# Ordering of DMA completions that share a semaphore: expert weight loads, expert output stores and final output stores, with marker increments placed after waits

A Trainium2 kernel in raw Bass, reviewed for correctness before it was run.

## The reference

~~~python
import math
import jax, jax.numpy as jnp
from jax import lax
import numpy as np
D_MODEL = 1024
BATCH = 1
SEQ = 2048
DEPTH = 1
CHUNK = 64
D_MIX = D_MODEL
HEAD_DIM = 64
NORM_EPS = 1e-6
RWKV_WIDTH = D_MIX // 2
RWKV_HEADS = RWKV_WIDTH // HEAD_DIM
DECAY_LORA = 32
ICLR_LORA = 32
GATE_LORA = 96
RWKV_COLS = 3 * RWKV_WIDTH + DECAY_LORA + ICLR_LORA + GATE_LORA
GN_EPS = 64e-5
ATT_WIDTH = D_MIX - RWKV_WIDTH
ATT_Q_HEADS = ATT_WIDTH // HEAD_DIM
ATT_KV_HEADS = 2
ATT_GROUP = ATT_Q_HEADS // ATT_KV_HEADS
WINDOW = 128
WINDOW_CHUNKS = WINDOW // CHUNK
KEY_BAND = WINDOW_CHUNKS * CHUNK
ATT_COLS = (ATT_Q_HEADS + 2 * ATT_KV_HEADS) * HEAD_DIM
IN_COLS = RWKV_COLS + ATT_COLS
REL_BUCKETS = 32
REL_MAX_DIST = 128
NEG_INF = -1e30
N_GROUPS = 4
EXPERTS_PER_GROUP = 8
N_EXPERTS = N_GROUPS * EXPERTS_PER_GROUP
TOP_K = 2
D_EXPERT = D_MODEL // 2
ROW_BLOCK = 128
kernel_name = "hybrid_rwkv7_swa_sink_hmoe_block"
def rms_norm(x, g):
    xf = x.astype(jnp.float32)
    y = xf * lax.rsqrt(jnp.mean(jnp.square(xf), axis=-1, keepdims=True) + NORM_EPS)
    return (y * g.astype(jnp.float32)).astype(x.dtype)
def modulate(h, shift, scale):
    return h * (1 + scale[:, None, :]) + shift[:, None, :]
def t5_bucket(rel):
    half = REL_BUCKETS // 2
    exact = half // 2
    bucket = jnp.where(rel > 0, half, 0)
    n = jnp.abs(rel)
    nf = jnp.maximum(n, 1).astype(jnp.float32)
    large = exact + (jnp.log(nf / exact) / math.log(REL_MAX_DIST / exact) * (half - exact)).astype(jnp.int32)
    large = jnp.minimum(large, half - 1)
    return bucket + jnp.where(n < exact, n, large)
def wkv7_scan(r, w, k, v, a, b):
    Bb, S, H, N = r.shape
    def step(state, inp):
        r_t, w_t, k_t, v_t, a_t, b_t = inp
        sa = jnp.einsum('bhvk,bhk->bhv', state, a_t)
        state = (state * w_t[:, :, None, :] + sa[..., None] * b_t[:, :, None, :]
                 + v_t[..., None] * k_t[:, :, None, :])
        y = jnp.einsum('bhvk,bhk->bhv', state, r_t)
        return state, y
    xs = (jnp.moveaxis(r, 1, 0), jnp.moveaxis(w, 1, 0), jnp.moveaxis(k, 1, 0),
          jnp.moveaxis(v, 1, 0), jnp.moveaxis(a, 1, 0), jnp.moveaxis(b, 1, 0))
    state0 = jnp.zeros((Bb, H, N, N), jnp.float32)
    _, ys = lax.scan(step, state0, xs)
    return jnp.moveaxis(ys, 0, 1)
def rwkv7_time_mix(feat, shift_mix, w0, w2, a0, a2, g2, k_k, k_a, r_k, ln_w, ln_b):
    Bb, S, _ = feat.shape
    H, N, C = RWKV_HEADS, HEAD_DIM, RWKV_WIDTH
    prev = jnp.pad(feat, ((0, 0), (1, 0), (0, 0)))[:, :S]
    feat = feat + (prev - feat) * shift_mix
    r, k, v, w_lo, a_lo, g_lo = jnp.split(
        feat, [C, 2 * C, 3 * C, 3 * C + DECAY_LORA, 3 * C + DECAY_LORA + ICLR_LORA], axis=-1)
    w = -jax.nn.softplus(-(w0 + jnp.tanh(w_lo) @ w2)) - 0.5
    decay = jnp.exp(-jnp.exp(w.astype(jnp.float32)))
    iclr = jax.nn.sigmoid(a0 + a_lo @ a2)
    gate = jax.nn.sigmoid(g_lo) @ g2
    def heads(t):
        return t.reshape(Bb, S, H, N).astype(jnp.float32)
    kk = heads(k * k_k)
    kk = kk / jnp.maximum(jnp.linalg.norm(kk, axis=-1, keepdims=True), 1e-12)
    k = k * (1 + (iclr - 1) * k_a)
    r_h, k_h, v_h, a_h = heads(r), heads(k), heads(v), heads(iclr)
    y = wkv7_scan(r_h, heads(decay), k_h, v_h, -kk, kk * a_h)
    mu = jnp.mean(y, axis=-1, keepdims=True)
    var = jnp.mean(jnp.square(y - mu), axis=-1, keepdims=True)
    y = (y - mu) * lax.rsqrt(var + GN_EPS) * ln_w.reshape(H, N).astype(jnp.float32) \
        + ln_b.reshape(H, N).astype(jnp.float32)
    y = y + jnp.sum(r_h * k_h * r_k.astype(jnp.float32), axis=-1, keepdims=True) * v_h
    return (y.reshape(Bb, S, C) * gate).astype(feat.dtype)
def swa_sink_attention(q, k, v, q_g, k_g, sinks, rel_bias):
    Bb, S = q.shape[0], q.shape[1]
    nC = S // CHUNK
    q = rms_norm(q, q_g).astype(jnp.float32)
    k = rms_norm(k, k_g).astype(jnp.float32)
    v = v.astype(jnp.float32)
    qc = q.reshape(Bb, nC, CHUNK, ATT_KV_HEADS, ATT_GROUP, HEAD_DIM)
    def band(t):
        tc = t.reshape(Bb, nC, CHUNK, ATT_KV_HEADS, HEAD_DIM)
        tp = jnp.pad(tc, ((0, 0), (WINDOW_CHUNKS - 1, 0), (0, 0), (0, 0), (0, 0)))
        return jnp.concatenate([tp[:, j:j + nC] for j in range(WINDOW_CHUNKS)], axis=2)
    kb, vb = band(k), band(v)
    logits = jnp.einsum('bcqhgd,bckhd->bhgcqk', qc, kb) * (HEAD_DIM ** -0.5)
    i = jnp.arange(CHUNK)[:, None]
    j = jnp.arange(KEY_BAND)[None, :]
    rel = j - (WINDOW_CHUNKS - 1) * CHUNK - i
    bias = rel_bias.astype(jnp.float32)[t5_bucket(rel)]
    bias = jnp.transpose(bias, (2, 0, 1)).reshape(ATT_KV_HEADS, ATT_GROUP, 1, CHUNK, KEY_BAND)
    c_idx = jnp.arange(nC)[:, None]
    valid = (c_idx - (WINDOW_CHUNKS - 1) + (jnp.arange(KEY_BAND) // CHUNK)[None, :]) >= 0
    logits = jnp.where(valid[:, None, :], logits + bias, NEG_INF)
    sink = jnp.broadcast_to(
        sinks.astype(jnp.float32).reshape(1, ATT_KV_HEADS, ATT_GROUP, 1, 1, 1),
        logits.shape[:-1] + (1,))
    probs = jax.nn.softmax(jnp.concatenate([logits, sink], axis=-1), axis=-1)[..., :KEY_BAND]
    out = jnp.einsum('bhgcqk,bckhd->bcqhgd', probs, vb)
    return out.reshape(Bb, S, ATT_WIDTH)
def hier_moe(h, grp_w, grp_b, exp_w, exp_b, w1, w3, w2):
    Bb, S, D = h.shape
    T = Bb * S
    ht = h.reshape(T, D)
    grp_logits = (ht @ grp_w + grp_b).astype(jnp.float32)
    grp = jnp.argmax(grp_logits, axis=-1)
    grp_gate = jnp.take_along_axis(jax.nn.softmax(grp_logits, axis=-1), grp[:, None], axis=-1)[:, 0]
    exp_logits = (ht @ exp_w + exp_b).astype(jnp.float32).reshape(T, N_GROUPS, EXPERTS_PER_GROUP)
    exp_logits = jnp.take_along_axis(exp_logits, grp[:, None, None], axis=1)[:, 0]
    top_val, top_idx = lax.top_k(exp_logits, TOP_K)
    top_w = jax.nn.softmax(top_val, axis=-1) * grp_gate[:, None]
    expert = grp[:, None] * EXPERTS_PER_GROUP + top_idx
    A = T * TOP_K
    e_flat = expert.reshape(A)
    tok_flat = jnp.repeat(jnp.arange(T, dtype=jnp.int32), TOP_K)
    w_flat = top_w.reshape(A)
    order = jnp.argsort(e_flat)
    e_sorted = e_flat[order]
    counts = jnp.bincount(e_flat, length=N_EXPERTS)
    padded = (counts + ROW_BLOCK - 1) // ROW_BLOCK * ROW_BLOCK
    pad_end = jnp.cumsum(padded)
    pad_start = pad_end - padded
    start = jnp.cumsum(counts) - counts
    dest = pad_start[e_sorted] + jnp.arange(A) - start[e_sorted]
    n_blocks = -(-(A + N_EXPERTS * (ROW_BLOCK - 1)) // ROW_BLOCK)
    R = n_blocks * ROW_BLOCK
    row_tok = jnp.full((R,), T, jnp.int32).at[dest].set(tok_flat[order])
    row_w = jnp.zeros((R,), jnp.float32).at[dest].set(w_flat[order])
    block_e = jnp.minimum(
        jnp.searchsorted(pad_end, jnp.arange(n_blocks) * ROW_BLOCK, side='right'), N_EXPERTS - 1)
    x_pad = jnp.concatenate([ht, jnp.zeros((1, D), ht.dtype)], axis=0)
    xb = x_pad[row_tok].reshape(n_blocks, ROW_BLOCK, D)
    def expert_block(args):
        xblk, e = args
        return (jax.nn.silu(xblk @ w1[e]) * (xblk @ w3[e])) @ w2[e]
    yb = lax.map(expert_block, (xb, block_e)).reshape(R, D)
    out = jnp.zeros((T + 1, D), h.dtype).at[row_tok].add((yb * row_w[:, None]).astype(h.dtype))
    return out[:T].reshape(Bb, S, D)
def setup_inputs(seed: int = 0) -> dict:
    key = jax.random.key(seed)
    ks = jax.random.split(key, 32)
    L, D, C = DEPTH, D_MODEL, RWKV_WIDTH
    nrm = jax.random.normal
    f32 = jnp.float32
    return {
        "x": nrm(ks[0], (BATCH, SEQ, D), f32),
        "c": nrm(ks[1], (BATCH, D), f32),
        "ada_w": nrm(ks[2], (L, D, 6 * D), f32) * D ** -0.5,
        "ada_b": nrm(ks[3], (L, 6 * D), f32) * 0.02,
        "norm1_g": 1.0 + 0.05 * nrm(ks[4], (L, D), f32),
        "w_in": nrm(ks[5], (L, D, IN_COLS), f32) * D ** -0.5,
        "rwkv_shift_mix": jax.random.uniform(ks[6], (L, RWKV_COLS), f32),
        "rwkv_w0": jax.random.uniform(ks[7], (L, C), f32, minval=-6.0, maxval=1.0),
        "rwkv_w2": nrm(ks[8], (L, DECAY_LORA, C), f32) * 0.1,
        "rwkv_a0": nrm(ks[9], (L, C), f32) * 0.1,
        "rwkv_a2": nrm(ks[10], (L, ICLR_LORA, C), f32) * 0.5 * ICLR_LORA ** -0.5,
        "rwkv_g2": nrm(ks[11], (L, GATE_LORA, C), f32) * GATE_LORA ** -0.5,
        "rwkv_k_k": 0.85 + 0.05 * nrm(ks[12], (L, C), f32),
        "rwkv_k_a": 1.0 + 0.05 * nrm(ks[13], (L, C), f32),
        "rwkv_r_k": 0.1 * nrm(ks[14], (L, RWKV_HEADS, HEAD_DIM), f32),
        "rwkv_ln_w": 1.0 + 0.05 * nrm(ks[15], (L, C), f32),
        "rwkv_ln_b": 0.01 * nrm(ks[16], (L, C), f32),
        "q_norm_g": 1.0 + 0.05 * nrm(ks[17], (L, HEAD_DIM), f32),
        "k_norm_g": 1.0 + 0.05 * nrm(ks[18], (L, HEAD_DIM), f32),
        "attn_sinks": 0.5 * nrm(ks[19], (L, ATT_Q_HEADS), f32),
        "rel_bias": 0.5 * nrm(ks[20], (REL_BUCKETS, ATT_Q_HEADS), f32),
        "w_out": nrm(ks[21], (L, D_MIX, D), f32) * D_MIX ** -0.5,
        "norm2_g": 1.0 + 0.05 * nrm(ks[22], (L, D), f32),
        "router_grp_w": nrm(ks[23], (L, D, N_GROUPS), f32) * D ** -0.5,
        "router_grp_b": 0.01 * nrm(ks[24], (L, N_GROUPS), f32),
        "router_exp_w": nrm(ks[25], (L, D, N_EXPERTS), f32) * D ** -0.5,
        "router_exp_b": 0.01 * nrm(ks[26], (L, N_EXPERTS), f32),
        "exp_w1": nrm(ks[27], (L, N_EXPERTS, D, D_EXPERT), f32) * D ** -0.5,
        "exp_w3": nrm(ks[28], (L, N_EXPERTS, D, D_EXPERT), f32) * D ** -0.5,
        "exp_w2": nrm(ks[29], (L, N_EXPERTS, D_EXPERT, D), f32) * D_EXPERT ** -0.5,
    }
def reference(x, c, ada_w, ada_b, norm1_g, w_in, rwkv_shift_mix, rwkv_w0, rwkv_w2, rwkv_a0,
              rwkv_a2, rwkv_g2, rwkv_k_k, rwkv_k_a, rwkv_r_k, rwkv_ln_w, rwkv_ln_b, q_norm_g,
              k_norm_g, attn_sinks, rel_bias, w_out, norm2_g, router_grp_w, router_grp_b,
              router_exp_w, router_exp_b, exp_w1, exp_w3, exp_w2):
    Bb, S, _ = x.shape
    q_end = RWKV_COLS + ATT_Q_HEADS * HEAD_DIM
    k_end = q_end + ATT_KV_HEADS * HEAD_DIM
    for l in range(DEPTH):
        mod = jax.nn.silu(c) @ ada_w[l] + ada_b[l]
        sh1, sc1, gt1, sh2, sc2, gt2 = jnp.split(mod, 6, axis=-1)
        h = modulate(rms_norm(x, norm1_g[l]), sh1, sc1)
        proj = h @ w_in[l]
        y_rwkv = rwkv7_time_mix(proj[..., :RWKV_COLS], rwkv_shift_mix[l], rwkv_w0[l],
                                rwkv_w2[l], rwkv_a0[l], rwkv_a2[l], rwkv_g2[l], rwkv_k_k[l],
                                rwkv_k_a[l], rwkv_r_k[l], rwkv_ln_w[l], rwkv_ln_b[l])
        q = proj[..., RWKV_COLS:q_end].reshape(Bb, S, ATT_Q_HEADS, HEAD_DIM)
        k = proj[..., q_end:k_end].reshape(Bb, S, ATT_KV_HEADS, HEAD_DIM)
        v = proj[..., k_end:].reshape(Bb, S, ATT_KV_HEADS, HEAD_DIM)
        y_att = swa_sink_attention(q, k, v, q_norm_g[l], k_norm_g[l], attn_sinks[l],
                                   rel_bias).astype(h.dtype)
        y = jnp.concatenate([y_rwkv.astype(h.dtype), y_att], axis=-1) @ w_out[l]
        x = x + gt1[:, None, :] * y
        h2 = modulate(rms_norm(x, norm2_g[l]), sh2, sc2)
        x = x + gt2[:, None, :] * hier_moe(h2, router_grp_w[l], router_grp_b[l], router_exp_w[l],
                                           router_exp_b[l], exp_w1[l], exp_w3[l], exp_w2[l])
    return x
_drawn_inputs = setup_inputs
def setup_inputs(seed=0):
    import zlib
    import numpy as np
    out = dict(_drawn_inputs(seed))
    spreads = {}
    factors = {'rwkv_a0': 2.852,
     'rwkv_ln_b': 17.936,
     'q_norm_g': 6.086,
     'k_norm_g': 5.202,
     'attn_sinks': 64.0,
     'router_grp_b': 15.307,
     'router_exp_b': 3.917,
     'rwkv_ln_w': 2.837}
    for name, (base, spread) in spreads.items():
        noise = np.random.default_rng([zlib.crc32(name.encode()), seed]).standard_normal(out[name].shape)
        drawn = base * np.exp(spread * noise) if base else spread * noise
        out[name] = __import__('jax').numpy.asarray(drawn.astype(out[name].dtype))
    for name, factor in factors.items():
        out[name] = (out[name] * factor).astype(out[name].dtype)
    return out
~~~

## The kernel before

This version failed with a semaphore race:

~~~text
SemaphoreRace: PE (I-9003) waits for semaphore $194 s_weights >= 192, which can be met by SP (I-8821) (incremented it to 160), SP (I-8822) (incremented it to 176), SP (I-8823) (incremented it to 192) and also by SP (I-8846) (incremented it to 208), SP (I-8847) (incremented it to 224), SP (I-8848) (incremented it to 240): on hardware the wait may pass after either.
~~~

Parts that the change does not touch are left out, as marked.

~~~python
from contextlib import ExitStack
import numpy as np
import concourse.bass as bass
from concourse import mybir
F32 = mybir.dt.float32
I32 = mybir.dt.int32
U32 = mybir.dt.uint32
ALU = mybir.AluOpType
ACT = mybir.ActivationFunctionType
AX = mybir.AxisListType
D = 1024
T = 2048
P = 128
NT = T // P
KD = D // P
CHUNK = 64
HD = 64
C = 512
H = C // HD
CC = C // P
LORA_WA = 64
LORA_G = 96
RW_COLS = 3 * C + LORA_WA + LORA_G
QH, KVH = 8, 2
IN_COLS = RW_COLS + (QH + 2 * KVH) * HD
NF = 3 * CC + 2
LAMBDA = float(np.exp(-0.5))
NEG = -1e30
KEYS = 192
NG, EG, NE, FE = 4, 8, 32, 512
NR = NG + NE
NB = (2 * T + NE * (P - 1)) // P + 1
LEVELS = (1, 2, 4, 8, 16, 32)
COLS = {}
# ... lines 35 to 39 left out
NCOLS = _at
ROWS = {}
# ... lines 42 to 45 left out
NROWS = _at
CONSTS = {}
_at = 0
for _n, _w in (("ident", P), ("scan", C), ("mmask", 4 * P), ("level", len(LEVELS) * P), ("headsel", 2),
               ("before", P), ("ones", P), ("iota_e", NE), ("group_e", NE), ("block_row", NB),
               ("token", NT), ("sel8", C)):
    CONSTS[_n] = (_at, _at + _w)
    _at += _w
NCONST = _at
PK = {}
# ... lines 56 to 60 left out
NPK = _at
def shape_constants():
# ... lines 63 to 68 left out
    put("scan", np.tile((np.arange(C) % CHUNK != 0)[None, :], (P, 1)))
# ... lines 70 to 77 left out
    put("iota_e", np.tile(np.arange(NE)[None], (P, 1)))
    put("group_e", np.tile(np.arange(NE)[None] // EG, (P, 1)))
    put("block_row", np.tile(P * np.arange(NB)[None], (P, 1)))
    put("token", np.arange(P)[:, None] + P * np.arange(NT)[None])
    ch = np.arange(C)
    put("sel8", (ch[None, :] // HD) == np.arange(8)[:, None])
# ... lines 84 to 95 left out
IN_GROUPS = {"r": ("A0", 0), "k": ("A1", 1), "v": ("A0", 2), "lora": ("A1", 3)}
class Sync:
    def __init__(self, nc, ctx):
        self.nc, self.ctx, self.sems = nc, ctx, {}
    def __getitem__(self, name):
        if name not in self.sems:
            self.sems[name] = self.ctx.enter_context(self.nc.semaphore("s_" + name))
        return self.sems[name]
    def wait(self, eng, name, value):
        if isinstance(value, int) and value <= 0:
            return
        eng.wait_ge(self[name], value)
class Banks:
    def __init__(self, sync, prefix, uses, nt, ahead=()):
        self.sync, self.prefix, self.uses, self.nt, self.ahead = sync, prefix, uses, nt, ahead
    def _nth(self, bank, use, t):
# ... lines 112 to 114 left out
        if use in early:
            return early.index(use) if isinstance(t, int) and t == 0 else len(early) + len(uses) * (t - 1) + at
        if isinstance(t, int) and t == self.nt - 1:
            at -= sum(u in early for u in uses[:at])
        return len(early) + len(uses) * t + at
    def wait_free(self, pe, bank, use, t):
        self.sync.wait(pe, f"{self.prefix}{bank}_free", self._nth(bank, use, t))
    def full(self, ins, bank):
        ins.then_inc(self.sync[f"{self.prefix}{bank}_full"], 1)
    def wait_full(self, eng, bank, use, t):
        if isinstance(t, int) and t < 0:
            return
        self.sync.wait(eng, f"{self.prefix}{bank}_full", self._nth(bank, use, t) + 1)
    def free(self, ins, bank):
        ins.then_inc(self.sync[f"{self.prefix}{bank}_free"], 1)
    def wait_read(self, eng, bank, use, t):
        if isinstance(t, int) and t < 0:
            return
        self.sync.wait(eng, f"{self.prefix}{bank}_free", self._nth(bank, use, t) + 1)
class Arena:
    def __init__(self, tensor, at=0):
# ... lines 136 to 236 left out
def pass1(nc, S, ps, V, dram, nt):
    B = Banks(S, "a", USES1, nt, ahead=("xT", "r", "k", "v", "lora", "q", "kv"))
# ... lines 239 to 242 left out
    ORDER = (("norm", 1), ("att1", 0), ("lora1", 0), ("xT", 1), ("in_r", 1), ("ew1", 0), ("in_k", 1), ("ev_r", 1),
             ("ew2", 0), ("att2", 0), ("in_v", 1), ("ev_k", 1), ("ew3", 0), ("att3_0", 0), ("in_lora", 1),
             ("ev_v", 1), ("tok", 0), ("att4_0", 0), ("att3_1", 0), ("in_q", 1), ("ev_lora", 1), ("att4_1", 0),
             ("in_kv", 1), ("ev_q", 1), ("att5", 0), ("ev_kv", 1))
    def run(eng, steps):
        def tile(t, parity, front=True, back=True):
            for name, ahead in ORDER:
# ... lines 250 to 254 left out
        if nt > 4:
            with eng.Fori(1, nt // 2 - 1) as u:
                tile(2 * u, 0)
                tile(2 * u + 1, 1)
        tile(nt - 2, 0)
        tile(nt - 1, 1, front=False)
    with nc.Block() as block:
        @block.sync
        def _(sp):
            def load_x(n, b):
                B.wait_full(sp, "T1", "xT", n - 1)
                sp.dma_start(V["x"], dram["x"][bass.ds(n * P, P), :]).then_inc(S["x"], 16)
            def store(t, b):
                S.wait(sp, "ya", t + 1)
                B.wait_read(sp, "T0", "tokK", t)
                sp.dma_start(dram["mid"][bass.ds(t, 1)].rearrange("a p n -> (a p) n"), V["pk_all"]).then_inc(S["stored"], 16)
            run(sp, {"norm": load_x, "att5": store})
            sp.wait_ge(S["stored"], 16 * nt)
# ... lines 273 to 527 left out
        def _(dve):
# ... lines 529 to 602 left out
            def att3(g):
                def go(t, b):
# ... lines 605 to 619 left out
                    dve.tensor_scalar(V["negm"][:, g4], V["negm"][:, g4], -1.0, None, ALU.mult).then_inc(S["negm"], 1)
                    if g == 1 and isinstance(t, int) and t == 0:
                        dve.tensor_copy(V["bias_v"][0:64, :, 0:64], V["bias_first"][0:64])
                return go
# ... lines 624 to 640 left out
def views(nc, ctx):
    total = 53200
    arena = ctx.enter_context(nc.sbuf_tensor("arena", [P, total], F32))
    V = {}
# ... lines 645 to 654 left out
    V["S"] = a.take(CC * HD)
    for name, w in (("idx", 2 * NT), ("top_w", 2 * NT)):
        V[name] = a.take(w)
    V["base_end"] = a.at
# ... lines 659 to 692 left out
_LV = range(1, len(LEVELS))
# ... lines 694 to 700 left out
def views2(V, arena, total):
    a = Arena(arena, V["base_end"])
    for name, w in (("w_out", KD * D), ("w_router", KD * NR), ("gt1", D), ("pk0", NPK), ("pk1", NPK), ("MT", 4 * P * H),
                    ("X", P * H), ("XT", P * H), ("Z", P * H), ("ET0", P * H), ("ET1", P * H), ("G", C), ("U0", C),
                    ("WT", C), ("U", C), ("Stmp", C // 2), ("mu", 8), ("var", 8), ("rsy", 8), ("yc", C), ("sqy", C),
# ... lines 706 to 710 left out
    W = {n[1:]: v for n, v in V.items() if n[0] == "2"}
    for n in ("w_out", "w_router", "yT", "h2T"):
        W[n] = split(W[n], KD)
    for n in ("MT", "X", "XT", "Z", "ET0", "ET1"):
# ... lines 715 to 724 left out
def pass2(nc, S, ps, V, W, ins, dram, nt):
    B = Banks(S, "b", USES2, nt, ahead=sum((USES2[b] for b in ("Z0", "Z1", "X0", "X1", "YE")), ()))
# ... lines 727 to 729 left out
    MT, X, XT, Z, ET = W["MT"], W["X"], W["XT"], W["Z"], W["ET"]
# ... lines 731 to 734 left out
    M_BANKS = ("Z0", "Z1", "X0", "X1")
    last = len(LEVELS) - 1
    ORDER = (("M", 1), ("nrm", 0), ("x2", 1), ("lvl1", 1), ("yT", 0), ("load", 2), ("lvl2", 1), ("o0", 0), ("lvl3", 1),
             ("o1", 0), ("res", 0), ("lvl4", 1), ("norm2", 0), ("lvl5", 1), ("h2T", 0), ("W", 1), ("route", 0),
             ("S0", 1), ("S1", 1))
    def run(eng, steps):
        def tile(t, parity, front=True, back=True):
            for name, ahead in ORDER:
# ... lines 743 to 747 left out
        if nt > 4:
            with eng.Fori(1, nt // 2 - 1) as u:
                tile(2 * u, 0)
                tile(2 * u + 1, 1)
        tile(nt - 2, 0)
        tile(nt - 1, 1, front=False)
    with nc.Block() as block:
        @block.sync
        def _(sp):
            def load(n, b):
                if isinstance(n, int) and n >= nt:
                    return
                B.wait_full(sp, "O1", "yT", n - 2)
                sp.dma_start(W[f"pk{b}"], dram["mid"][bass.ds(n, 1)].rearrange("a p n -> (a p) n")).then_inc(S[f"pack{b}"], 16)
            def residual(t, b):
                S.wait(sp, "x1_out", 16 * t)
                S.wait(sp, "xn2", t)
                sp.dma_start(W["x1"], dram["x"][bass.ds(t * P, P), :]).then_inc(S["xres"], 16)
            def store_x1(t, b):
                S.wait(sp, "x1", t + 1)
                sp.dma_start(dram["x1"][bass.ds(t * P, P), :], W["x1"]).then_inc(S["x1_out"], 16)
            def store_xn2(t, b):
                S.wait(sp, "xn2", t + 1)
                sp.dma_start(dram["xn2"][bass.ds(t * P, P), :], W["xn2"]).then_inc(S["xn2_out"], 16)
            load(0, 0)
            sp.dma_start(W["w_out"], ins["w_out"].rearrange("(k p) n -> p k n", p=P)).then_inc(S["w_out"], 16)
            sp.dma_start(W["w_router"], ins["w_router"].rearrange("(k p) n -> p k n", p=P)).then_inc(S["w_out"], 16)
            sp.dma_start(W["gt1"], dram["gates"][:, 0:D]).then_inc(S["w_out"], 16)
            run(sp, {"load": load, "nrm": residual, "res": store_x1, "norm2": store_xn2})
            sp.wait_ge(S["zero_row"], 1)
            sp.dma_start(dram["xn2"][T:T + 1, :], W["junk2"][0:1, :]).then_inc(S["xn2_out"], 16)
# ... lines 779 to 781 left out
        def _(pe):
            def wait_pack(n, b):
                S.wait(pe, f"pack{b}", 16 * (n // 2) + 16 if isinstance(n, int) else 8 * (n - b) + 16)
            def M(n, b):
                wait_pack(n, b)
# ... lines 787 to 831 left out
                B.wait_free(pe, "Z0", "G", n)
                for h in range(H):
                    mm = pe.matmul(bank["Z0"][:, hs(h)], MT[:, h, 256:384], pk["V"][:, hs(h)], start=True, stop=True)
                B.full(mm, "Z0")
                for g in range(2):
                    B.wait_read(pe, f"X{g}", f"x{last}", n)
                B.wait_free(pe, "X0", "WT", n)
                for h in range(H):
                    hp, c = half(h)
                    mm = pe.matmul(bank["X0"][hp:hp + 64, P * c:P * c + P], pk["A"][:, hs(h)], XT[:, h, :],
                                   start=True, stop=True)
                B.full(mm, "X0")
                B.wait_read(pe, "Z0", "G", n)
                B.wait_free(pe, "Z1", "I", n)
                for h in range(H):
                    mm = pe.matmul(bank["Z1"][:, hs(h)], XT[:, h, :], W["G"][:, hs(h)], start=True, stop=True)
                B.full(mm, "Z1")
            def scan(q):
                rows = slice(64 * q, 64 * q + 64)
                def go(n, b):
                    pk = W["pk"][b]
                    if q == 0:
                        for e, name in enumerate(("YE", "YO")):
                            B.wait_free(pe, name, "y", n)
                            for c in range(CC):
                                h = 2 * c + e
                                pe.matmul(bank[name][:, hs(c)], MT[:, h, 384:512], pk["V"][:, hs(h)],
                                          start=(c == 0), stop=False, skip_group_check=True)
                        B.wait_read(pe, "X0", "WT", n)
                    S.wait(pe, "state", 2 * n + q)
                    for e, name in enumerate(("Z0", "Z1")):
                        B.wait_free(pe, name, f"U{q}", n)
                        pe.wait_ge(S["w_out"], 48)
                        for c in range(CC):
                            hp = 64 * e
                            mm = pe.matmul(bank[name][rows, hs(c)], W["WT"][hp:hp + 64, P * c + 64 * q:P * c + 64 * q + 64],
                                           St[hp:hp + 64, c, :], start=True, stop=True)
                        B.full(mm, name)
                    for e, name in enumerate(("YE", "YO")):
                        for c in range(CC):
                            hp = 64 * e
                            pe.matmul(bank[name][rows, hs(c)], pk["AR"][hp:hp + 64, c, 1, rows],
                                      St[hp:hp + 64, c, :], start=False, stop=False, skip_group_check=True)
                    B.wait_free(pe, "X1", f"D{q}", n)
                    for e in range(2):
                        B.wait_read(pe, f"Z{e}", f"U{q}", n)
                    pe.wait_ge(S["w_out"], 48)
                    for h in range(H):
                        hp, c = half(h)
                        for i, (f, rhs) in enumerate((("B", W["U"]), ("K", pk["V"]))):
                            mm = pe.matmul(bank["X1"][hp:hp + 64, hs(c)], pk[f][rows, hs(h)], rhs[rows, hs(h)],
                                           start=(i == 0), stop=(i == 1))
                    B.full(mm, "X1")
                    if q == 1:
                        for e, name in enumerate(("YE", "YO")):
                            for c in range(CC):
                                h = 2 * c + e
                                mm = pe.matmul(bank[name][:, hs(c)], MT[:, h, 128:256], W["U"][:, hs(h)],
                                               start=False, stop=(c == CC - 1), skip_group_check=True)
                            B.full(mm, name)
                return go
            def yT(t, b):
                pk = W["pk"][b]
                for name, src in (("O1", pk["ya"]), ("O0", W["yc"])):
                    B.wait_free(pe, name, "yT", t)
                    if name == "O0":
                        S.wait(pe, "yr", t + 1)
                    for c in range(CC):
                        mm = pe.transpose(bank[name][:, P * c:P * c + P], src[:, P * c:P * c + P], ident)
                    B.full(mm, name)
            def o(n0):
                def go(t, b):
                    name = f"O{n0}"
                    for other in ("O0", "O1"):
                        B.wait_read(pe, other, "yT", t)
                    for kk in range(KD):
                        mm = pe.matmul(bank[name][:, :], W["yT"][:, kk, :], W["w_out"][:, kk, 512 * n0:512 * n0 + 512],
                                       start=(kk == 0), stop=(kk == KD - 1))
                    B.full(mm, name)
# ... lines 911 to 919 left out
            def route(t, b):
# ... lines 921 to 925 left out
                B.full(mm, "O0")
            pe.wait_ge(S["w_out"], 48)
            run(pe, {"M": M, "x2": x2, **{f"lvl{l}": lvl(l) for l in _LV}, "W": Wstep, "S0": scan(0), "S1": scan(1),
                     "yT": yT, "o0": o(0), "o1": o(1), "h2T": h2T, "route": route})
# ... lines 930 to 1002 left out
        def _(dve):
# ... lines 1004 to 1037 left out
            def nrm(t, b):
# ... lines 1039 to 1066 left out
                dve.tensor_tensor(W["yc"], W["yc"], pk["gate"], ALU.mult).then_inc(S["yr"], 1)
            def res(t, b):
                S.wait(dve, "xres", 16 * t + 16)
                for n0 in range(2):
# ... lines 1071 to 1082 left out
            def route(t, b):
# ... lines 1084 to 1107 left out
                dve.drain()
                dve.tensor_copy(V["idx"][:, bass.ds(2 * t, 2)], W["ei8"][:, 0:2])
                S.wait(dve, "de", t + 1)
                dve.scalar_tensor_tensor(W["w0_"], W["de"], 1.0, W["gs"], ALU.add, ALU.mult)
                dve.drain()
                dve.reciprocal(W["w0_"], W["w0_"])
                dve.drain()
                dve.tensor_copy(V["top_w"][:, bass.ds(2 * t, 1)], W["w0_"])
                dve.tensor_tensor(V["top_w"][:, bass.ds(2 * t + 1, 1)], W["w0_"], W["de"], ALU.mult)
            dve.wait_ge(S["g8_fill"], 1)
            dve.wait_ge(S["w_out"], 48)
            run(dve, {"M": M, "x2": x2, **{f"lvl{l}": lvl(l) for l in _LV}, "W": Wstep, "S0": scan(0), "S1": scan(1),
                      "nrm": nrm, "res": res, "norm2": norm2, "route": route})
SLOTS = 3
SLOT = 3 * KD * FE
def views3(V, arena, total):
    a = Arena(arena, V["base_end"])
    W = {}
    for name, w in (("slots", SLOTS * SLOT), ("gt2", D), ("xT", D), ("h", FE), ("hT", FE), ("xg", D), ("ysb", D),
                    ("sg", FE), ("dest", 2 * NT), ("row_tok", NB + 1), ("idx_now", 1), ("tab", 2 * NB + NE), ("nblk", 1)):
        W[name] = a.take(w)
    W["idx_now2"] = [a.take(2).bitcast(U32) for _ in range(2)]
    for name in ("dest", "idx_now"):
        W[name] = W[name].bitcast(U32)
    for name in ("row_tok", "tab", "nblk"):
        W[name] = W[name].bitcast(I32)
    at = a.at
    for name, w in (("oh0", NT * NE), ("oh1", NT * NE), ("ohs", NT * NE), ("pre", (NT + 1) * NE)):
        W[name] = a.take(w)
    for name in ("cnt", "nb", "nbi", "eb", "pend", "pstart"):
        W[name] = a.take(NE)
    for name in ("destf", "desti", "lo", "hi", "lof", "hif", "pos", "tokI"):
        W[name] = a.take(2 * NT)
    for name in ("be", "bei", "bef", "m3", "m3f"):
        W[name] = a.take(NB)
    assert a.at <= total, (a.at, at)
    W["cmp"] = arena[:, V["base_end"] + SLOTS * SLOT + D:V["base_end"] + SLOTS * SLOT + D + NB * NE]
    for name in ("nbi", "desti", "lo", "hi", "tokI", "bei", "m3"):
        W[name] = W[name].bitcast(I32)
    W["pos"] = W["pos"].bitcast(U32)
    return W
def dispatch(nc, S, ps, V, W, ins, dram):
# ... lines 1150 to 1152 left out
    with nc.Block() as block:
        @block.sync
        def _(sp):
# ... lines 1156 to 1159 left out
            sp.dma_start(dram["row_tok"].rearrange("(p b) o -> p (b o)", p=P), W["row_tok"]).then_inc(S["filled"], 16)
            sp.wait_ge(S["tok_rows"], 16 * 2 * NT)
            sp.dma_start(W["row_tok"], dram["row_tok"].rearrange("(p b) o -> p (b o)", p=P)).then_inc(S["filled"], 16)
            sp.wait_ge(S["filled"], 32)
        @block.gpsimd
        def _(pool):
            pool.memset(W["row_tok"], T).then_inc(S["fill"], 1)
            pool.wait_ge(S["filled"], 16)
            pool.wait_ge(S["pos"], 1)
            for i in range(2 * NT):
                pool.indirect_dma_start(dram["row_tok"], bass.IndirectOffsetOnAxis(ap=W["pos"][:, i:i + 1], axis=0),
                                        W["tokI"][:, i:i + 1], None).then_inc(S["tok_rows"], 16)
            pool.wait_ge(S["tok_rows"], 16 * 2 * NT)
        @block.tensor
        def _(pe):
            pe.wait_ge(S["pre"], 1)
            pe.matmul(ps[0][:, :], k("before"), W["ohs"], start=True, stop=False)
            pe.matmul(ps[0][:, :], k("ones"), W["pre"][:, 0:NT * NE], start=False, stop=True)
            pe.matmul(ps[1][:, 0:NE], k("ones"), W["pre"][:, NT * NE:], start=True, stop=True).then_inc(S["rank"], 1)
        @block.vector
        def _(dve):
            def do(ins, wait=True):
                if wait:
                    dve.drain()
            iota = k("iota_e").unsqueeze(1).to_broadcast([P, NT, NE])
            for c in range(2):
                dve.tensor_tensor(te(W[f"oh{c}"]), iota, idx[:, :, c:c + 1].to_broadcast([P, NT, NE]), ALU.is_equal)
            dve.memset(W["pre"][:, 0:NE], 0.0)
            do(dve.tensor_copy(W["tokI"].rearrange("p (t c) -> p t c", c=2), per_channel(k("token"), 2)))
            do(dve.tensor_tensor(W["ohs"], W["oh0"], W["oh1"], ALU.add))
            for t in range(NT):
                a = slice(NE * t, NE * t + NE)
                i = dve.tensor_tensor(W["pre"][:, NE * t + NE:NE * t + 2 * NE], W["pre"][:, a], W["ohs"][:, a], ALU.add)
                if t == NT - 1:
                    i.then_inc(S["pre"], 1)
                else:
# ... lines 1196 to 1204 left out
            do(dve.tensor_scalar(W["pstart"], W["pstart"], float(P), None, ALU.mult))
            do(dve.tensor_tensor(te(W["ohs"]), te(ps[0][:, :]), W["pstart"].unsqueeze(1).to_broadcast([P, NT, NE]), ALU.add))
            for c in range(2):
                dve.tensor_tensor(W[f"oh{c}"], W[f"oh{c}"], W["ohs"], ALU.mult)
            dve.drain()
            destf = W["destf"].rearrange("p (t c) -> p t c", c=2)
            for c in range(2):
                dve.tensor_reduce(destf[:, :, c:c + 1], te(W[f"oh{c}"]), AX.X, ALU.add)
            dve.drain()
            dve.tensor_copy(W["dest"], W["destf"])
            do(dve.tensor_copy(W["desti"], W["destf"]))
            dve.tensor_scalar(W["lo"], W["desti"], P - 1, None, ALU.bitwise_and)
            do(dve.tensor_scalar(W["hi"], W["desti"], 7, None, ALU.arith_shift_right))
            dve.tensor_copy(W["lof"], W["lo"])
            do(dve.tensor_copy(W["hif"], W["hi"]))
            do(dve.scalar_tensor_tensor(W["destf"], W["lof"], float(NB + 1), W["hif"], ALU.mult, ALU.add))
            dve.tensor_copy(W["pos"], W["destf"]).then_inc(S["pos"], 1)
            be3 = W["cmp"].rearrange("p (b e) -> p b e", e=NE)
            do(dve.tensor_tensor(be3, W["pend"].unsqueeze(1).to_broadcast([P, NB, NE]), per_channel(k("block_row"), NE),
                                 ALU.is_le))
            do(dve.tensor_reduce(W["be"], be3, AX.X, ALU.add))
            do(dve.tensor_scalar(W["be"], W["be"], float(NE - 1), None, ALU.min))
            do(dve.tensor_scalar(W["bef"], W["be"], 11.0, None, ALU.mult))
            do(dve.tensor_copy(W["bei"], W["bef"]))
            do(dve.tensor_scalar(W["m3"], W["bei"], 5, None, ALU.arith_shift_right))
            do(dve.tensor_copy(W["m3f"], W["m3"]))
            do(dve.scalar_tensor_tensor(W["m3f"], W["m3f"], -float(SLOTS), W["be"], ALU.mult, ALU.add))
            dve.tensor_scalar(W["tab"][:, 0:NB], W["m3f"], float(SLOT), None, ALU.mult)
            dve.tensor_scalar(W["tab"][:, NB:2 * NB], W["be"], 48.0, 48.0, ALU.mult, ALU.add)
            dve.tensor_scalar(W["tab"][:, 2 * NB:], W["eb"], 1.0, None, ALU.add)
            dve.tensor_copy(W["nblk"], W["eb"][:, NE - 1:NE])
def load_expert(eng, S, W, ins, e, slot):
    base = W["slots"][:, SLOT * slot:SLOT * slot + SLOT]
    for i, (name, rows) in enumerate((("w1", KD), ("w3", KD), ("w2e", FE // P))):
        src = ins[name][bass.ds(e, 1)].rearrange("a (k p) n -> p (a k) n", p=P)
        eng.dma_start(split(base[:, KD * FE * i:KD * FE * i + KD * FE], rows), src).then_inc(S["weights"], 16)
def experts(nc, S, ps, V, W, ins, dram):
    ident = V["k"]("ident")
    bank = dict(zip(("HA", "HB", "HT", "X0", "X1", "Y0", "Y1"), ps))
    xT, hT, h = split(W["xT"], KD), split(W["hT"], FE // P), W["h"]
    with nc.Block() as block:
        @block.sync
        def _(sp):
            def load(e, slot):
                done = sp.value_load(W["tab"][0:1, bass.ds(2 * NB + e - SLOTS, 1)], min_val=1, max_val=NB + 1)
                sp.wait_ge(S["blocks_done"], done)
                load_expert(sp, S, W, ins, e, slot)
            with sp.Fori(1, NE // SLOTS) as j:
                for i in range(SLOTS):
                    load(SLOTS * j + i, i)
            for e in range(NE // SLOTS * SLOTS, NE):
                load(e, e % SLOTS)
        @block.gpsimd
        def _(pool):
            def gather(b):
                pool.tensor_copy(W["idx_now"].bitcast(I32), W["row_tok"][:, bass.ds(b, 1)])
                pool.drain()
                pool.indirect_dma_start(W["xg"], None, dram["xn2"],
                                        bass.IndirectOffsetOnAxis(ap=W["idx_now"], axis=0)).then_inc(S["xg"], 16)
            nblk = pool.value_load(W["nblk"][0:1, 0:1], min_val=1, max_val=NB)
            gather(0)
            with pool.Fori(0, NB) as b:
                with pool.If(b < nblk):
                    pool.wait_ge(S["x_turned"], b + 1)
                    gather(b + 1)
        @block.tensor
        def _(pe):
            def turn_x(b):
                pe.wait_ge(S["xg"], 16 * b + 16)
                for g in range(2):
                    for i in range(4):
                        c = 4 * g + i
                        mm = pe.transpose(bank[f"X{g}"][:, P * i:P * i + P], W["xg"][:, P * c:P * c + P], ident)
                mm.then_inc(S["x_turned"], 1)
            nblk = pe.value_load(W["nblk"][0:1, 0:1], min_val=1, max_val=NB)
            pe.sem_inc(S["blocks_done"], 1)
            turn_x(0)
            with pe.Fori(0, NB) as b:
                with pe.If(b < nblk):
                    slot = pe.value_load(W["tab"][0:1, bass.ds(b, 1)], min_val=0, max_val=(SLOTS - 1) * SLOT)
                    in_at = pe.value_load(W["tab"][0:1, bass.ds(b + NB, 1)], min_val=48, max_val=48 * NE)
                    w = lambda i, kk, n0, n: W["slots"][:, bass.ds(slot + KD * FE * i + kk + n0, n)]
                    pe.wait_ge(S["weights"], in_at)
                    pe.wait_ge(S["xT"], b + 1)
                    for g, name in enumerate(("HA", "HB")):
# ... lines 1290 to 1301 left out
                        if g == 0:
                            pe.wait_ge(S["y_read"], b + 1)
                        for n0 in range(2):
                            for c in (2 * g, 2 * g + 1):
                                mm = pe.matmul(bank[f"Y{n0}"][:, :], hT[:, c, :], w(2, D * c, 512 * n0, 512),
                                               start=(c == 0), stop=(c == 3))
                        if g == 0:
                            turn_x(b + 1)
                    mm.then_inc(S["blocks_done"], 1)
        @block.scalar
        def _(act):
            def turned_x(b):
                act.wait_ge(S["x_turned"], b + 1)
                for c in range(KD):
                    a = act.activation(xT[:, c, :], bank[f"X{c // 4}"][:, P * (c % 4):P * (c % 4) + P], ACT.Identity,
                                       scale=V["s2"][:, c:c + 1], bias=V["b2"][:, c:c + 1])
                a.then_inc(S["xT"], 1)
            nblk = act.value_load(W["nblk"][0:1, 0:1], min_val=1, max_val=NB)
            act.sem_inc(S["y_out"], 16)
            turned_x(0)
            with act.Fori(0, NB) as b:
                with act.If(b < nblk):
                    for g, name in enumerate(("HA", "HB")):
                        act.wait_ge(S["up"], 2 * b + g + 1)
                        act.activation(W["sg"][:, 256 * g:256 * g + 256], bank[name][:, 0:256],
                                       ACT.Sigmoid).then_inc(S["sg"], 1)
                        if g == 1:
                            turned_x(b + 1)
                        act.wait_ge(S["h_turned"], 2 * b + g + 1)
                        act.activation(hT[:, 2 * g:2 * g + 2, :], split(bank["HT"][:, 256 * g:256 * g + 256], 2),
                                       ACT.Copy).then_inc(S["hT"], 1)
                    act.wait_ge(S["y_read"], b + 2)
                    act.dma_start(dram["y"][bass.ds(b * P, P), :], W["ysb"]).then_inc(S["y_out"], 16)
            act.wait_ge(S["y_out"], nblk * 16 + 16)
        @block.vector
        def _(dve):
            nblk = dve.value_load(W["nblk"][0:1, 0:1], min_val=1, max_val=NB)
            dve.sem_inc(S["y_read"], 1)
            with dve.Fori(0, NB) as b:
                with dve.If(b < nblk):
                    for g, name in enumerate(("HA", "HB")):
                        cols = slice(256 * g, 256 * g + 256)
                        dve.wait_ge(S["sg"], 2 * b + g + 1)
                        dve.tensor_tensor(W["sg"][:, cols], W["sg"][:, cols], bank[name][:, 0:256], ALU.mult)
                        dve.drain()
                        dve.tensor_tensor(h[:, cols], W["sg"][:, cols], bank[name][:, 256:512], ALU.mult).then_inc(S["h"], 1)
                    dve.wait_ge(S["blocks_done"], b + 2)
                    dve.wait_ge(S["y_out"], b * 16 + 16)
                    for n0 in range(2):
                        cols = slice(512 * n0, 512 * n0 + 512)
                        i = dve.tensor_tensor(W["ysb"][:, cols], bank[f"Y{n0}"][:, :], W["gt2"][:, cols], ALU.mult)
                    i.then_inc(S["y_read"], 1)
def combine(nc, S, V, W, dram):
    a = [W["slots"][:, 4 * D * b:4 * D * b + 4 * D] for b in range(2)]
    buf = [{n: split(a[b], 4)[:, i, :] for i, n in enumerate(("y0", "y1", "x1", "res"))} for b in range(2)]
    def run(eng, step):
        for t in range(2):
            step(t, t)
        with eng.Fori(1, NT // 2) as u:
            for b in range(2):
                step(2 * u + b, b)
    with nc.Block() as block:
        @block.sync
        def _(sp):
            def step(t, b):
                S.wait(sp, "summed", t - 1)
                sp.dma_start(buf[b]["x1"], dram["x1"][bass.ds(t * P, P), :]).then_inc(S[f"x1_in{b}"], 16)
            run(sp, step)
        @block.gpsimd
        def _(pool):
            def step(t, b):
                S.wait(pool, "summed", t - 1)
                for c in range(2):
                    pool.tensor_copy(W["idx_now2"][b][:, c:c + 1], W["dest"][:, bass.ds(2 * t + c, 1)])
                pool.drain()
                for c in range(2):
                    pool.indirect_dma_start(buf[b][f"y{c}"], None, dram["y"],
                                            bass.IndirectOffsetOnAxis(ap=W["idx_now2"][b][:, c:c + 1],
                                                                      axis=0)).then_inc(S[f"y_in{b}"], 16)
            run(pool, step)
        @block.vector
        def _(dve):
            def step(t, b):
                m = buf[b]
                S.wait(dve, f"x1_in{b}", 8 * (t - b) + 16)
                S.wait(dve, f"y_in{b}", 16 * (t - b) + 32)
                S.wait(dve, "stored_out", 16 * (t - 1))
                dve.scalar_tensor_tensor(m["x1"], m["y0"], V["top_w"][:, bass.ds(2 * t, 1)], m["x1"], ALU.mult, ALU.add)
                dve.drain()
                dve.scalar_tensor_tensor(m["res"], m["y1"], V["top_w"][:, bass.ds(2 * t + 1, 1)], m["x1"], ALU.mult,
                                         ALU.add).then_inc(S["summed"], 1)
            run(dve, step)
        @block.scalar
        def _(act):
            def step(t, b):
                S.wait(act, "summed", t + 1)
                act.dma_start(dram["out"][bass.ds(t * P, P), :], buf[b]["res"]).then_inc(S["stored_out"], 16)
            run(act, step)
            act.wait_ge(S["stored_out"], 16 * NT)
def program(nc, ins, out, nt=NT, stages=9):
    with ExitStack() as ctx:
        S = Sync(nc, ctx)
        ps = [ctx.enter_context(nc.psum_tensor(f"ps{i}", [P, 512], F32)) for i in range(8)]
        V, arena, total = views(nc, ctx)
        scratch = lambda n, shape, dt=F32: nc.dram_tensor(n, shape, dt, kind="Internal").ap()
        dram = {"x": ins["x"], "gates": scratch("gates", [P, 2 * D]), "mid": scratch("mid", [NT, P, NPK]),
                "x1": scratch("x1", [T, D]), "xn2": scratch("xn2", [T + 1, D]),
                "row_tok": scratch("row_tok", [(NB + 1) * P, 1], I32), "y": scratch("y", [NB * P, D]), "out": out}
        setup(nc, S, ps, V, ins, dram)
        pass1(nc, S, ps, V, dram, nt)
        W = views2(V, arena, total)
        pass2(nc, S, ps, V, W, ins, dram, nt)
        if stages < 3:
            return
        W = views3(V, arena, total)
        dispatch(nc, S, ps, V, W, ins, dram)
        experts(nc, S, ps, V, W, ins, dram)
        combine(nc, S, V, W, dram)
def host_arrays(inputs):
    a = {n: np.asarray(v) for n, v in inputs.items()}
    cols = np.zeros((P, NCOLS), np.float32)
    def col(name, v):
        v = v.reshape(-1)
        lo, hi = COLS[name]
        cols[:, lo:hi] = v.reshape(hi - lo, P).T
    mix = a["rwkv_shift_mix"].reshape(-1)
    col("mix", np.concatenate([mix[:3 * C + LORA_WA], np.zeros(P - LORA_WA, np.float32),
                               mix[3 * C + LORA_WA:], np.zeros(P - LORA_G, np.float32)]))
    for name, src in (("c", "c"), ("ada_b", "ada_b"), ("n1g", "norm1_g"), ("n2g", "norm2_g"), ("w0", "rwkv_w0"),
                      ("a0", "rwkv_a0"), ("k_k", "rwkv_k_k"), ("k_a", "rwkv_k_a"), ("r_k", "rwkv_r_k")):
        col(name, a[src])
# ... lines 1433 to 1436 left out
    return {"x": a["x"].reshape(T, D), "cols": cols, "rows": rows, "consts": consts, "onehot": onehot,
            "gate_b": np.concatenate([b[2], b[5]])[None, :],
            "ada_w": a["ada_w"][0], "w_in": a["w_in"][0], "w2": a["rwkv_w2"][0], "a2": a["rwkv_a2"][0],
            "g2": a["rwkv_g2"][0], "rel_bias": a["rel_bias"], "w_out": a["w_out"][0],
            "w_router": np.concatenate([a["router_grp_w"][0], a["router_exp_w"][0]], 1),
            "w1": a["exp_w1"][0], "w3": a["exp_w3"][0], "w2e": a["exp_w2"][0]}
def kernel(**inputs):
# ... lines 1444 to 1447 left out
    ins = {n: nc.dram_tensor(n, v.shape, mybir.dt.from_np(v.dtype), kind="ExternalInput").ap() for n, v in arrays.items()}
    out = nc.dram_tensor("out", (T, D), F32, kind="ExternalOutput").ap()
# ... lines 1450 to 1453 left out
~~~

## The change

The change makes every wait on a DMA-counted semaphore reachable by exactly one set of transfers. Expert weights are loaded one expert at a time: each load first waits until all earlier weight transfers have landed. The final stores count on one semaphore per buffer, and the block output store is issued on every trip so that its total is a constant. Plain increments on `pe_passed`, `sp_passed` and `act_passed` take the place of redundant waits, or follow a wait, as an instruction of their own.

~~~diff
--- before.py
+++ after.py
@@ -860,9 +860,9 @@
                         B.wait_read(pe, "X0", "WT", n)
                     S.wait(pe, "state", 2 * n + q)
                     for e, name in enumerate(("Z0", "Z1")):
                         B.wait_free(pe, name, f"U{q}", n)
-                        pe.wait_ge(S["w_out"], 48)
+                        pe.sem_inc(S["pe_passed"], 1)
                         for c in range(CC):
                             hp = 64 * e
                             mm = pe.matmul(bank[name][rows, hs(c)], W["WT"][hp:hp + 64, P * c + 64 * q:P * c + 64 * q + 64],
                                            St[hp:hp + 64, c, :], start=True, stop=True)
@@ -874,9 +874,9 @@
                                       St[hp:hp + 64, c, :], start=False, stop=False, skip_group_check=True)
                     B.wait_free(pe, "X1", f"D{q}", n)
                     for e in range(2):
                         B.wait_read(pe, f"Z{e}", f"U{q}", n)
-                    pe.wait_ge(S["w_out"], 48)
+                    pe.sem_inc(S["pe_passed"], 1)
                     for h in range(H):
                         hp, c = half(h)
                         for i, (f, rhs) in enumerate((("B", W["U"]), ("K", pk["V"]))):
                             mm = pe.matmul(bank["X1"][hp:hp + 64, hs(c)], pk[f][rows, hs(h)], rhs[rows, hs(h)],
@@ -1233,8 +1233,11 @@
             dve.tensor_scalar(W["tab"][:, NB:2 * NB], W["be"], 48.0, 48.0, ALU.mult, ALU.add)
             dve.tensor_scalar(W["tab"][:, 2 * NB:], W["eb"], 1.0, None, ALU.add)
             dve.tensor_copy(W["nblk"], W["eb"][:, NE - 1:NE])
 def load_expert(eng, S, W, ins, e, slot):
+    S.wait(eng, "weights", 48 * e)
+    if not isinstance(e, int):
+        eng.sem_inc(S["sp_passed"], 1)
     base = W["slots"][:, SLOT * slot:SLOT * slot + SLOT]
     for i, (name, rows) in enumerate((("w1", KD), ("w3", KD), ("w2e", FE // P))):
         src = ins[name][bass.ds(e, 1)].rearrange("a (k p) n -> p (a k) n", p=P)
         eng.dma_start(split(base[:, KD * FE * i:KD * FE * i + KD * FE], rows), src).then_inc(S["weights"], 16)
@@ -1247,8 +1250,9 @@
         def _(sp):
             def load(e, slot):
                 done = sp.value_load(W["tab"][0:1, bass.ds(2 * NB + e - SLOTS, 1)], min_val=1, max_val=NB + 1)
                 sp.wait_ge(S["blocks_done"], done)
+                sp.sem_inc(S["sp_passed"], 1)
                 load_expert(sp, S, W, ins, e, slot)
             with sp.Fori(1, NE // SLOTS) as j:
                 for i in range(SLOTS):
                     load(SLOTS * j + i, i)
@@ -1330,10 +1334,11 @@
                         act.wait_ge(S["h_turned"], 2 * b + g + 1)
                         act.activation(hT[:, 2 * g:2 * g + 2, :], split(bank["HT"][:, 256 * g:256 * g + 256], 2),
                                        ACT.Copy).then_inc(S["hT"], 1)
                     act.wait_ge(S["y_read"], b + 2)
-                    act.dma_start(dram["y"][bass.ds(b * P, P), :], W["ysb"]).then_inc(S["y_out"], 16)
-            act.wait_ge(S["y_out"], nblk * 16 + 16)
+                    act.sem_inc(S["act_passed"], 1)
+                act.dma_start(dram["y"][bass.ds(b * P, P), :], W["ysb"]).then_inc(S["y_out"], 16)
+            act.wait_ge(S["y_out"], 16 * NB + 16)
         @block.vector
         def _(dve):
             nblk = dve.value_load(W["nblk"][0:1, 0:1], min_val=1, max_val=NB)
             dve.sem_inc(S["y_read"], 1)
@@ -1384,9 +1389,9 @@
             def step(t, b):
                 m = buf[b]
                 S.wait(dve, f"x1_in{b}", 8 * (t - b) + 16)
                 S.wait(dve, f"y_in{b}", 16 * (t - b) + 32)
-                S.wait(dve, "stored_out", 16 * (t - 1))
+                S.wait(dve, f"stored_out{b}", 8 * (t - b))
                 dve.scalar_tensor_tensor(m["x1"], m["y0"], V["top_w"][:, bass.ds(2 * t, 1)], m["x1"], ALU.mult, ALU.add)
                 dve.drain()
                 dve.scalar_tensor_tensor(m["res"], m["y1"], V["top_w"][:, bass.ds(2 * t + 1, 1)], m["x1"], ALU.mult,
                                          ALU.add).then_inc(S["summed"], 1)
@@ -1394,11 +1399,12 @@
         @block.scalar
         def _(act):
             def step(t, b):
                 S.wait(act, "summed", t + 1)
-                act.dma_start(dram["out"][bass.ds(t * P, P), :], buf[b]["res"]).then_inc(S["stored_out"], 16)
+                act.dma_start(dram["out"][bass.ds(t * P, P), :], buf[b]["res"]).then_inc(S[f"stored_out{b}"], 16)
             run(act, step)
-            act.wait_ge(S["stored_out"], 16 * NT)
+            for b in range(2):
+                act.wait_ge(S[f"stored_out{b}"], 8 * NT)
 def program(nc, ins, out, nt=NT, stages=9):
     with ExitStack() as ctx:
         S = Sync(nc, ctx)
         ps = [ctx.enter_context(nc.psum_tensor(f"ps{i}", [P, 512], F32)) for i in range(8)]
~~~

## The check

The check is the build for the chip, then a run in the instruction-level simulator with its race detector on. The run must end, and the outputs must be finite and agree with the reference within bounds. The ways it can end:

A. it passes
B. a data race: two accesses to the same memory (SBUF, PSUM or DRAM) that nothing orders, a PSUM bank conflict among them
C. a semaphore race: a wait that different increments can meet, or an increment or clear that is not ordered with a wait and can change what the wait sees
D. deadlock or hang: instructions wait on each other for ever, whether the build finds the cycle, the simulator stops, or the run times out
E. NaN or inf turns up in an output or on the way
F. wrong values: finite, but they differ from the reference by more than the check allows
G. a read of memory that was never written or still holds another tile's data, or an access out of bounds
H. the build refuses the kernel: no space, an operand or instruction that the hardware rules do not allow, or a check of the builder such as low-precision accumulation
I. the chip stops the program with an error

## The review, before the run

**`weights`, the reported race.** Three DMAs per expert add 16 each, so expert e takes the count from 48e to 48e+48. PE waits for `in_at` = 48·be+48.

`load_expert` now begins with `S.wait(eng, "weights", 48 * e)`. Expert 4's transfers (208, 224, 240) are therefore issued only after SP has seen 192, and only expert 3's three DMAs can carry the count to 192. Intermediate values such as 160 are waited on by nobody. The Trainium skill's page "DMA: Bandwidth & Descriptors" gives the hazard: completions of a later DMA can fill an earlier one's count. Here the two are never in flight together.

**Trips and deadlock.** `Fori(1, 10)` covers e = 3..29, and the tail covers 30 and 31. Experts 0 to 2 must be loaded earlier, in elided code, presumably with an integer e: e = 0 skips the wait, 1 waits for 48 and 2 for 96. Load e needs load e-1 landed and the blocks of e-3 done. PE needs load e. There is no cycle.

**Slot reuse.** The wait `blocks_done >= done` stays, with done = eb[e-3]+1 against PE's initial increment. Combine's buffers take columns 0..8191, inside slot 0 (12288 wide). Expert 30 is the last in slot 0, and SP waits for 48·31 before issuing expert 31. An unused expert 31 would touch slot 1 only.

**`y_out`.** NB = 8160//128+1 = 64. ACT adds 16, then one DMA per trip adds 16, which gives 1040 = `16 * NB + 16`.

For b < nblk, DVE waits for 16b+16 before it writes `ysb`. Store b is issued only after `y_read >= b+2`, which follows that write, so the stores are serial there.

For b >= nblk, ACT issues stores back to back. They read `ysb`, which nobody writes any more, and write disjoint rows of `y`. Only the final wait counts them, and it needs all of them. Those rows hold stale finite data, and combine's `dest` never names them. At least one block always runs, so `ysb` is initialised.

**`stored_out{b}`.** Step t reuses `res` from t-2. With t = 2u+b the wait `8 * (t - b)` is 16u, exactly the u earlier stores of that parity. The next store of the parity follows `summed >= t+1`, after the DVE wait. The two first steps give 0 and are skipped. The final 8·16 = 128 equals eight stores of 16.

**Rest of combine.**
- `x1_in{b}` and `y_in{b}` reach 16 and 32 per use, and the next use waits for `summed >= t-1`.
- `idx_now2[b]` is rewritten only after DVE consumed the gathers that used it.
- `top_w` and `dest` come from earlier blocks.

**Experts, other buffers.**
- `xg` and `idx_now`: gather b+1 follows `x_turned >= b+1`, after PE has waited for gather b.
- X0/X1: PE waits for `xT >= b+1` before `turn_x(b+1)`.
- `xT`: rewritten after `up` 2b+2.
- Y banks: guarded by `y_read >= b+1`.

The elided middle of the PE loop is unchanged.

**Pass 2.** The removed `pe.wait_ge(S["w_out"], 48)` calls were redundant: PE waits for it once before `run`. The bank and `state` waits stay in place. Nobody waits on `pe_passed` (96 increments at most), `sp_passed` or `act_passed`, so they create no new race.

**Build.** Net four more semaphores. If numbering climbs from $194, the remaining ones end well below 256. `sem_inc` and expression-valued waits are already used. Shapes and layouts are unchanged.

**Numerics.** No arithmetic changed. Whether routing near-ties stay within bounds cannot be read from the change.

**Least trusted place:** the experts/combine tail, because the earlier run stopped at an expert-3 wait and probably never reached it. The store moved outside the `If` deserves the closest look. It relies on `act.wait_ge(S["y_read"], b + 2)` inside the taken branch; program order on ACT covers that.

Chances: A 0.64, B 0.07, C 0.11, D 0.03, E 0.01, F 0.08, G 0.02, H 0.03, I 0.01.

Forecast: A.

## The result

The version passed the check.

## Why

**Expert weights.** The earlier run decides this place. PE's wait for 192 could be met by expert 3's three transfers (160, 176, 192) and also by expert 4's (208, 224, 240).

Now `S.wait(eng, "weights", 48 * e)` stands before the three DMAs. Expert 4's are issued only once the count is 192, so only expert 3's can take it there. The same holds for every e, because PE waits for 48·e+48 and the next load waits for that same value. A wait for `48 * (e - 1)` would have left two experts in flight and the same race.

It does not deadlock. Load e needs load e-1 landed and the blocks of e-3 done, and those blocks need only experts up to e-3. The price is that just one expert's weights are in flight at a time, despite three slots.

**The tail into combine.** Combine's buffers take columns 0 to 8191, inside slot 0 (12288 wide). Expert 30 is the last load into slot 0. If experts 30 and 31 both got no block, no wait of PE covered its load. Expert 31's wait for 1488 now covers it. Expert 31 uses slot 1, which combine's buffers do not touch.

**Block output.** The store now runs on all 64 trips, and `act.wait_ge(S["y_out"], 16 * NB + 16)` asks for 1040, which is ACT's first 16 plus 64 stores of 16. All must land.

- In a used trip, DVE waits for 16b+16 before it writes `ysb`. Store b follows `act.wait_ge(S["y_read"], b + 2)`, so no later store can feed DVE's wait.
- The 4096 assignments fill 32 to 63 blocks, so at least one idle trip always stores. It writes an unused block of `y` from a `ysb` that no one writes any more.
- Had the final wait stayed at `nblk * 16 + 16`, idle stores could have filled the count for a real one still in flight.

**Final output.** Before, step t waited for `16 * (t - 1)` on one semaphore, while store t-1 could be in flight beside store t-2. With `stored_out{b}` and t = 2u+b, the wait is 16u, exactly the earlier stores of that buffer. The next store of that parity needs `summed >= t + 1`, which comes after DVE's wait. The closing waits ask for 128 each, and eight stores give 128. Moving only the increments to the new names would have left DVE waiting on a semaphore nobody raises.

**Pass 2.** The removed waits for `w_out` at 48 repeat the one before `run(pe, ...)`. The waits on banks and `state` remain. No shown line waits on `pe_passed`, `sp_passed` or `act_passed`.

**Not settled.** The earlier message names one wait only. It does not show whether `y_out` or `stored_out` would have been reported next. No run of a version with only some of these edits, or without the marker increments, is shown, so it is open whether the markers were needed. The result also does not say how many blocks the tested inputs filled.

## On a chip

The simulator pass leaves the chip's own timing and rounding open, and no chip run is shown. That the full increment means the data has landed, and that transfers of two uses must not feed one wait, rests on the Trainium skill's page "DMA: Bandwidth & Descriptors"; the code now keeps to this for `weights` and `stored_out{b}`.

## The review in hindsight

The forecast was right. The step that decided it was "only expert 3's three DMAs can carry the count to 192", reached by setting the new wait of load e+1 against PE's wait for expert e. It then carried the same counting to `y_out` (1040) and to `stored_out{b}` (16u, then 128), where the earlier run had given no report.

The count of idle stores could have gone one step further. With 32 to 63 used blocks out of 64 trips, an idle store happens in every run. With the store outside the `If`, the old total `nblk * 16 + 16` would therefore fall short of the full count in every run.

The review argued that the marker increments create no new race, but did not ask what purpose they serve. The result does not answer that either.

## What to carry to other kernels

When several DMAs in a loop raise one semaphore, ask for each wait whether a later use's transfers can already be in flight. If they can, one cure is to make the issuer wait for the earlier total first, another to give each buffer its own semaphore, as the skill's page "DMA: Bandwidth & Descriptors" advises. With one semaphore per buffer, still check that the buffer's next transfer is issued only after the wait on its earlier ones has passed, as `summed` ensures here. When a store moves out of a conditional, recount the final wait over all trips, and check what the extra trips read and write.
